# A change to a kernel

A Trainium2 kernel in Tile. Each change is traced through the code before it is run; then its result is given, and at the end why.

## The inputs

From the reference program:

~~~python
D_MODEL = 1024
BATCH = 1
SEQ = 256
DEPTH = 4
DEC_BATCH = 8
DEC_SEQ = 1
PAST_LEN = 2048
PAGE_SIZE = 128
N_MIXERS = 3
N_A = (DEPTH + 2) // 3
N_B = (DEPTH + 1) // 3
N_C = DEPTH // 3
CONV_A_W = 3
POOL_WINDOWS = (2, 4, 8, 16)
N_POOL_GROUPS = len(POOL_WINDOWS)
POOL_GROUP = D_MODEL // N_POOL_GROUPS
POOL_HIST = max(POOL_WINDOWS) - 1
CONV_C_W = 31
C_INNER = D_MODEL
MLP_HIDDEN = 4 * D_MODEL
EPS = 1e-6
kernel_name = "hybrid_conv_pool_conformer_decoder_step"
_first_inputs = setup_inputs
_narrow_inputs = setup_inputs
~~~

The reference program's inputs, by name, type and shape:

~~~text
x_prompt: float32 [1, 256, 1024]
x_sample: float32 [8, 1, 1024]
state_conv_a: float32 [2, 8, 2, 1024]
state_pool: float32 [1, 8, 15, 1024]
state_conv_c: float32 [1, 8, 30, 1024]
norm_mix_g: float32 [4, 1024]
norm_mlp_g: float32 [4, 1024]
norm_final_g: float32 [1024]
a_w_in: float32 [2, 1024, 3072]
a_conv_w: float32 [2, 3, 1024]
a_w_out: float32 [2, 1024, 1024]
b_w_group: float32 [1, 4, 256, 256]
b_scale: float32 [1, 1024]
c_w_pw1: float32 [1, 1024, 2048]
c_b_pw1: float32 [1, 2048]
c_conv_w: float32 [1, 31, 1024]
c_conv_b: float32 [1, 1024]
c_ln_g: float32 [1, 1024]
c_ln_b: float32 [1, 1024]
c_w_pw2: float32 [1, 1024, 1024]
c_b_pw2: float32 [1, 1024]
mlp_w1: float32 [4, 1024, 4096]
mlp_w2: float32 [4, 4096, 1024]
~~~

## The kernel

This version passes the check below.

~~~python
from contextlib import ExitStack
import concourse.bass as bass
import concourse.tile as tile
from concourse import mybir
from concourse._compat import with_exitstack
from concourse.masks import make_identity
F32 = mybir.dt.float32
F32R = mybir.dt.float32r
AF = mybir.ActivationFunctionType
ALU = mybir.AluOpType
D = 1024
NB = D // 128
SEQ = 256
DB = 8
T = SEQ + DB
EPS = 1e-6
HID = 4096
RING = 5
STAGE = 3
@with_exitstack
def decoder_trunk(ctx: ExitStack, tc: tile.TileContext, i, o):
    nc = tc.nc
    P = 128
    const = ctx.enter_context(tc.tile_pool(name="const", bufs=1))
    wst = ctx.enter_context(tc.tile_pool(name="wst", bufs=STAGE))
    wsp = ctx.enter_context(tc.tile_pool(name="wsp", bufs=RING))
    act = ctx.enter_context(tc.tile_pool(name="act", bufs=1))
    tmp = ctx.enter_context(tc.tile_pool(name="tmp", bufs=2))
    io = ctx.enter_context(tc.tile_pool(name="io", bufs=2))
    pmm = ctx.enter_context(tc.tile_pool(name="pmm", bufs=6, space=bass.MemoryType.PSUM))
    pst = ctx.enter_context(tc.tile_pool(name="pst", bufs=1, space=bass.MemoryType.PSUM))
    ptp = ctx.enter_context(tc.tile_pool(name="ptp", bufs=1, space=bass.MemoryType.PSUM))
    ctx.enter_context(tc.manual_schedule())
    ident = const.tile([P, P], F32, name="ident")
    ones = const.tile([P, P], F32, name="ones")
    def unit(w, r0, c0):
        return w[r0:r0 + 1024, c0:c0 + 256].rearrange("(k p) c -> p k c", p=P)
    units = []
    def mixer_units(layer):
        kind = layer % 3
        if kind == 0:
            w, wo = i["a_w_in"][layer // 3], i["a_w_out"][layer // 3]
            for j in range(4):
                for part in (1, 2, 0):
                    units.append(unit(w, 0, part * D + j * 256))
            for j in range(4):
                units.append(unit(wo, 0, j * 256))
        elif kind == 1:
            units.append(i["b_w_group"][0].rearrange("g (k p) e -> p (g k) e", p=P))
        else:
            for j in range(4):
                for part in (1, 0):
                    units.append(unit(i["c_w_pw1"][0], 0, part * D + j * 256))
            for j in range(4):
                units.append(unit(i["c_w_pw2"][0], 0, j * 256))
    def mlp_units(layer):
        for h in range(2):
            for j in range(8):
                units.append(unit(i["mlp_w1"][layer], 0, h * 2048 + j * 256))
            for j in range(4):
                for g in range(2):
                    units.append(unit(i["mlp_w2"][layer], h * 2048 + g * 1024, j * 256))
    for layer in range(4):
        mixer_units(layer)
        mlp_units(layer)
    staged = {}
    split = {}
    background = []
    nxt_load = [0]
    nxt_split = [0]
    taken = [0]
    lo_engine = [nc.vector]
    def load_to(n):
        while nxt_load[0] < min(n, len(units)):
            u = nxt_load[0]
            t = wst.tile([P, 8, 256], F32, tag="wst", name="wst")
            if u == 0:
                nc.sync.dma_start(out=t[:, 0:4], in_=units[u][:, 0:4])
                load_xin(1)
                nc.sync.dma_start(out=t[:, 4:8], in_=units[u][:, 4:8])
            else:
                nc.sync.dma_start(out=t, in_=units[u])
            staged[u] = t
            nxt_load[0] += 1
    def split_to(n):
        while nxt_split[0] < min(n, len(units)):
            u = nxt_split[0]
            nxt_split[0] += 1
            background.extend((u, k) for k in range(0, 8, 2))
    def piece(u, k):
        if k == 0:
            load_to(u + STAGE)
            split[u] = (
                wsp.tile([P, 8, 256], F32R, tag="whi", name="whi"),
                wsp.tile([P, 8, 256], F32R, tag="wlo", name="wlo"),
            )
        st, (hi, lo) = staged[u], split[u]
        nc.scalar.copy(hi[:, k:k + 2], st[:, k:k + 2])
        lo_engine[0].tensor_tensor(
            out=lo[:, k:k + 2], in0=st[:, k:k + 2], in1=hi[:, k:k + 2].bitcast(F32), op=ALU.subtract
        )
        if k == 6:
            staged.pop(u)
    def pump(n):
        n += min(n, max(0, len(background) - 4))
        for _ in range(min(n, len(background))):
            piece(*background.pop(0))
    def next_unit(begun=False):
        u = taken[0]
        taken[0] += 1
        while background and background[0][0] <= u and not begun:
            piece(*background.pop(0))
        split.pop(u - 1, None)
        return split[u]
    def done_units():
        split_to(taken[0] + RING)
    tails = []
    def tick():
        while tails:
            tails.pop(0)()
    later = []
    def run_later(n):
        for _ in range(min(n, len(later))):
            later.pop(0)()
    def mm(ps, w, c, k, xh, xl, n, first, last):
        hi, lo = w
        s = slice(c * P, (c + 1) * P)
        nc.tensor.matmul(ps[:, :n], hi[:, k, s], xh[:, :n], start=first, stop=False)
        nc.tensor.matmul(ps[:, :n], hi[:, k, s], xl[:, :n], start=False, stop=False)
        nc.tensor.matmul(ps[:, :n], lo[:, k, s], xh[:, :n], start=False, stop=last)
    def psum():
        return pmm.tile([P, 512], F32, tag="mm", name="mm")
    nc.gpsimd.memset(ones, 1.0)
    make_identity(nc, ident)
    xin = wsp.tile([P, 2, D], F32, tag="whi", name="xin")
    early = wsp.tile([P, 2, D], F32, tag="wlo", name="early")
    xs, sta = early[:DB, 0], early[:32, 1]
    vrows = io.tile([P, 5, P], F32, tag="io", name="vrows")
    pv = const.tile([P, 424], F32, name="pv")
    def load_xin(h):
        s = slice(h * 512, (h + 1) * 512)
        nc.sync.dma_start(out=xin[:, :, s], in_=i["x_prompt"][0, :, s].rearrange("(b p) d -> p b d", p=P))
    def load_vec(slot, r0, v):
        nc.sync.dma_start(out=vrows[r0:r0 + v.shape[0], slot, :], in_=v)
    def rows(ap):
        return ap.rearrange("l (k p) -> (l k) p", p=P)
    load_xin(0)
    nc.sync.dma_start(out=vrows[0:32, 0, :], in_=rows(i["norm_mix_g"]))
    nc.sync.dma_start(out=xs, in_=i["x_sample"].rearrange("b l d -> (b l) d"))
    load_to(2)
    cw = i["c_conv_w"][0].rearrange("t (k p) -> (t k) p", p=P)
    load_vec(1, 0, i["a_conv_w"].rearrange("l t (k p) -> (l t k) p", p=P))
    load_vec(1, 48, rows(i["norm_mlp_g"]))
    load_vec(1, 80, i["norm_final_g"].rearrange("(k p) -> k p", p=P))
    load_vec(1, 88, rows(i["b_scale"]))
    for r0, name in ((0, "c_b_pw1"), (16, "c_conv_b"), (24, "c_ln_g"), (32, "c_ln_b"), (40, "c_b_pw2")):
        load_vec(2, r0, rows(i[name]))
    load_vec(3, 0, cw[0:128])
    load_vec(4, 0, cw[128:248])
    nc.sync.dma_start(out=sta, in_=i["state_conv_a"].rearrange("l b t d -> (l b t) d"))
    V0 = {"mix": 0, "acw": 32, "mlp": 80, "fin": 112, "bsc": 120, "bpw1": 128, "cb": 144, "lng": 152, "lnb": 160,
          "bpw2": 168, "ccw": 176}
    def col(name, k):
        c = V0[name] + k
        return pv[:, c:c + 1]
    def vectors(slots):
        for slot, n, c0 in slots:
            ps = psum()
            nc.tensor.transpose(ps[:, 0:n], vrows[0:n, slot, :], ident[:n, :n])
            nc.vector.tensor_copy(out=pv[:, c0:c0 + n], in_=ps[:, 0:n])
    xall = act.tile([P, NB, T], F32, name="xall")
    x = [xall[:, k, :] for k in range(NB)]
    xh = [act.tile([P, T + DB], F32R, name=f"xh{k}") for k in range(NB)]
    xl = [act.tile([P, T + DB], F32R, name=f"xl{k}") for k in range(NB)]
    acc = act.tile([P, T], F32, name="acc")
    r = act.tile([P, T], F32, name="r")
    r2 = act.tile([P, T], F32, name="r2")
    def split_x(src, g, h, l):
        if g is None:
            nc.scalar.copy(h, src)
            tails.append(
                lambda: nc.vector.tensor_tensor(out=l, in0=src, in1=h.bitcast(F32), op=ALU.subtract)
            )
        else:
            nc.scalar.activation(h, src, AF.Copy, scale=g)
            tails.append(
                lambda: nc.vector.scalar_tensor_tensor(
                    out=l, in0=src, scalar=g, in1=h.bitcast(F32), op0=ALU.mult, op1=ALU.subtract
                )
            )
    def add_square(k):
        if k == 0:
            nc.scalar.activation(acc, x[k], AF.Square)
        else:
            sq = tmp.tile([P, T], F32, tag="sq", name="sq")
            nc.scalar.activation(sq, x[k], AF.Square)
            nc.gpsimd.tensor_tensor(out=acc, in0=acc, in1=sq, op=ALU.add)
    def x_ready(k, g):
        split_x(x[k], g(k), xh[k][:, :T], xl[k][:, :T])
        add_square(k)
    def rsqrt(v, s, out):
        nc.scalar.activation(s, v, AF.Sqrt)
        nc.vector.reciprocal(out, s)
        nc.vector.tensor_tensor(out=s, in0=out, in1=out, op=ALU.mult)
        nc.vector.scalar_tensor_tensor(out=s, in0=s, scalar=-0.5, in1=v, op0=ALU.mult, op1=ALU.mult)
        nc.vector.scalar_tensor_tensor(out=out, in0=s, scalar=1.5, in1=out, op0=ALU.add, op1=ALU.mult)
    def mean(out, sums):
        nc.vector.tensor_scalar(out=out, in0=sums, scalar1=1.0 / D, scalar2=EPS, op0=ALU.mult, op1=ALU.add)
    def root_tiles(n):
        return (
            tmp.tile([P, n], F32, tag="rv", name="rv", bufs=1),
            tmp.tile([P, n], F32, tag="rs", name="rs", bufs=1),
        )
    def stat_chain():
        ss = pst.tile([P, T], F32, tag="st", name="st")
        nc.tensor.matmul(ss, ones, acc, start=True, stop=True)
        v, s = root_tiles(T)
        mean(v, ss)
        rsqrt(v, s, r)
    def opening_unit(uh, ul, parts=None):
        w = next_unit(parts is not None)
        pss = [psum(), psum()]
        for k in range(NB):
            if parts:
                parts(k)
            elif k == NB - 1:
                tick()
            for c in range(2):
                mm(pss[c], w, c, k, uh[k], ul[k], T, k == 0, k == NB - 1)
        done_units()
        return pss
    def behind(evac, c, ps, flush=False):
        run_later(1)
        rest = evac(c, ps)
        if flush:
            rest()
            tick()
            pump(2)
        else:
            pump(2)
            tick()
            rest()
    def blocks(uh, ul, evac, flush=False):
        w = next_unit()
        for c in range(2):
            ps = psum()
            for k in range(NB):
                mm(ps, w, c, k, uh[k], ul[k], T, k == 0, k == NB - 1)
            if c == 1:
                done_units()
            behind(evac, c, ps, flush and c == 1)
    def opened(pss, evac):
        for c in range(2):
            behind(evac, c, pss[c])
    def wave(n, uh, ul, before):
        ws = [next_unit() for _ in range(n)]
        pss = [psum() for _ in range(2 * n)]
        for k in range(NB):
            before(k)
            for j, ps in enumerate(pss):
                mm(ps, ws[j // 2], j % 2, k, uh[k], ul[k], T, k == 0, k == NB - 1)
        done_units()
        return pss
    def load_x(k):
        ps = psum()
        s = slice(k * P, (k + 1) * P)
        nc.tensor.transpose(ps[:, 0:128], xin[:, 0, s], ident)
        nc.tensor.transpose(ps[:, 128:256], xin[:, 1, s], ident)
        nc.tensor.transpose(ps[:, 256:264], xs[:, s], ident[:DB, :DB])
        nc.vector.tensor_copy(out=x[k], in_=ps[:, :T])
        tick()
        g = col("mix", k)
        nc.scalar.activation(xh[k][:, :T], ps[:, :T], AF.Copy, scale=g)
        tails.append(
            lambda: nc.vector.scalar_tensor_tensor(
                out=xl[k][:, :T], in0=x[k], scalar=g, in1=xh[k][:, :T].bitcast(F32), op0=ALU.mult, op1=ALU.subtract
            )
        )
    apre = [const.tile([P, NB, DB], F32, name=f"apre{l}") for l in range(2)]
    cpre = const.tile([P, NB, DB], F32, name="cpre")
    held = {}
    def prepare_a():
        st = sta
        ps = psum()
        for k in range(NB):
            nc.tensor.transpose(ps[:, k * 32:(k + 1) * 32], st[:, k * P:(k + 1) * P], ident[:32, :32])
        sa = tmp.tile([P, NB, 2, DB, 2], F32, tag="sa", name="sa", bufs=1)
        nc.vector.tensor_copy(out=sa.rearrange("p k l b t -> p (k l b t)"), in_=ps[:, :256])
        for l in range(2):
            part = tmp.tile([P, NB, DB], F32, tag="sp", name="sp", bufs=1)
            for t, dst in ((0, part), (1, apre[l])):
                c0 = V0["acw"] + (l * 3 + t) * 8
                wt = pv[:, c0:c0 + 8].rearrange("p (k o) -> p k o", o=1).to_broadcast([P, NB, DB])
                nc.gpsimd.tensor_tensor(out=dst, in0=sa[:, :, l, :, t], in1=wt, op=ALU.mult)
            nc.gpsimd.tensor_tensor(out=apre[l], in0=apre[l], in1=part, op=ALU.add)
    def selector(name, n, skip, width):
        t = const.tile([n * width, n], F32, name=name)
        nc.gpsimd.memset(t, 1.0)
        nc.gpsimd.affine_select(
            out=t, in_=t, compare_op=ALU.is_ge, fill=0.0, base=-skip, pattern=[[-width, n]], channel_multiplier=1
        )
        nc.gpsimd.affine_select(
            out=t, in_=t, compare_op=ALU.is_ge, fill=0.0, base=width - 1, pattern=[[width, n]], channel_multiplier=-1
        )
        return t
    band = {}
    def pool_bands():
        edge = const.tile([P, 15], F32, name="edge")
        nc.gpsimd.memset(edge, 1.0)
        nc.gpsimd.affine_select(
            out=edge, in_=edge, compare_op=ALU.is_ge, fill=0.0, base=0, pattern=[[1, 15]], channel_multiplier=-1
        )
        count = const.tile([P, 15], F32, name="count")
        for c in range(15):
            nc.gpsimd.affine_select(
                out=edge[:, c:c + 1], in_=edge[:, c:c + 1], compare_op=ALU.not_equal, fill=-float(c), base=-c,
                pattern=[[0, 1]], channel_multiplier=1,
            )
            nc.gpsimd.memset(count[:, c:c + 1], 1.0 / (c + 1.0))
        band["count"] = count
        for g in range(4):
            win = 2 << g
            t = tmp.tile([P, 272], F32, tag="sa", name="bnd", bufs=1)
            full = t[:, 128:272]
            nc.gpsimd.memset(full, 1.0 / win)
            nc.gpsimd.affine_select(
                out=full, in_=full, compare_op=ALU.is_ge, fill=0.0, base=0, pattern=[[1, 144]], channel_multiplier=-1
            )
            nc.gpsimd.affine_select(
                out=full, in_=full, compare_op=ALU.is_ge, fill=0.0, base=win - 1, pattern=[[-1, 144]],
                channel_multiplier=1,
            )
            nc.gpsimd.tensor_tensor(out=t[:, 128:256], in0=t[:, 128:256], in1=ident, op=ALU.subtract)
            nc.gpsimd.tensor_copy(out=t[:, 0:128], in_=t[:, 128:256])
            nc.gpsimd.tensor_copy(out=t[:, 0:win - 1], in_=edge[:, 0:win - 1])
            band[g] = act.tile([P, 272], F32R, tag=f"gs{g}", name=f"band{g}")
            nc.scalar.copy(band[g], t)
            few = const.tile([16, DB], F32, name=f"few{g}")
            nc.gpsimd.memset(few, 0.0)
            for base, value in ((0, 1.0 / win - 1.0), (-8, 1.0 / win)):
                nc.gpsimd.affine_select(
                    out=few, in_=few, compare_op=ALU.not_equal, fill=value, base=base, pattern=[[-1, DB]],
                    channel_multiplier=1,
                )
            band["few", g] = const.tile([16, DB], F32R, name=f"fewr{g}")
            nc.scalar.copy(band["few", g], few)
    def load_b():
        held["b"] = io.tile([120, D], F32, tag="io", name="stb")
        nc.sync.dma_start(out=held["b"], in_=i["state_pool"][0].rearrange("b t d -> (b t) d"))
        held["sel"] = [selector(f"selb{g}", DB, 16 - (2 << g), 15) for g in range(4)]
    def prepare_b():
        st, sel = held.pop("b"), held.pop("sel")
        ps = psum()
        for k in range(NB):
            nc.tensor.matmul(ps[:, k * DB:(k + 1) * DB], st[:, k * P:(k + 1) * P], sel[k // 2], start=True, stop=True)
        bpre = tmp.tile([P, NB, DB], F32, tag="sp", name="bpre", bufs=1)
        nc.vector.tensor_copy(out=bpre.rearrange("p k b -> p (k b)"), in_=ps[:, :64])
        for k in range(NB):
            split_x(bpre[:, k, :], None, xh[k][:, T:], xl[k][:, T:])
        tick()
    def load_c(h):
        if h == 0:
            held["w"] = io.tile([120, D], F32, tag="io", name="wrow")
            for b in range(4):
                nc.sync.dma_start(out=held["w"][30 * b:30 * b + 30, :], in_=i["c_conv_w"][0, 0:30, :])
            held["sel"] = selector("selc", 4, 0, 30)
        st = io.tile([120, D], F32, tag="io", name="stc")
        nc.sync.dma_start(out=st, in_=i["state_conv_c"][0, 4 * h:4 * h + 4].rearrange("b t d -> (b t) d"))
        held["c"] = st
    def prepare_c(h):
        st = held.pop("c")
        nc.gpsimd.tensor_tensor(out=st, in0=st, in1=held["w"], op=ALU.mult)
        def sums():
            ps = psum()
            for k in range(NB):
                nc.tensor.matmul(
                    ps[:, k * 4:(k + 1) * 4], st[:, k * P:(k + 1) * P], held["sel"], start=True, stop=True
                )
            nc.vector.tensor_copy(
                out=cpre[:, :, 4 * h:4 * h + 4], in_=ps[:, :32].rearrange("p (k b) -> p k b", k=NB)
            )
        later.append(sums)
    class RowsOut:
        def __init__(self, finish, scale=None):
            self.finish, self.scale = finish, scale
        def put(self, k, src):
            if k == 0:
                self.t = io.tile([P, D], F32, tag="io", name="rows")
            if k % 4 == 0:
                self.ps = ptp.tile([P, 512], F32, tag="tp", name="tp")
            c = (k % 4) * P
            nc.tensor.transpose(self.ps[:, c:c + P], src, ident)
            if k % 4 == 3:
                dst = self.t[:, (k - 3) * P:(k + 1) * P]
                if self.scale is None:
                    nc.scalar.copy(dst, self.ps)
                else:
                    nc.scalar.activation(dst, self.ps, AF.Copy, scale=self.scale)
            if k == NB - 1:
                self.finish(self.t)
    def add_x(k, ps, ready, bias=None):
        if bias is None:
            nc.vector.tensor_tensor(out=x[k], in0=ps[:, :T], in1=x[k], op=ALU.add)
        else:
            nc.vector.scalar_tensor_tensor(
                out=x[k], in0=ps[:, :T], scalar=bias, in1=x[k], op0=ALU.add, op1=ALU.add
            )
        return lambda: ready(k)
    def hidden(n):
        return (
            [act.tile([P, T], F32R, tag=f"uh{m}", name=f"uh{m}") for m in range(n)],
            [act.tile([P, T], F32R, tag=f"ul{m}", name=f"ul{m}") for m in range(n)],
        )
    def mixer_a(l, ready, parts=None, extra=None):
        uh, ul = hidden(NB)
        def finish(t):
            nc.gpsimd.dma_start(out=o["new_conv_a_prompt"][l, 0], in_=t[118:120, :])
            nc.gpsimd.dma_start(out=o["new_conv_a_sample"][l, :, 1, :], in_=t[120:128, :])
        out_rows = RowsOut(finish)
        cs, zs, chs = {}, {}, {}
        def evac_c(e, ps):
            t1 = tmp.tile([P, T], F32, tag="t1", name="t1")
            nc.vector.tensor_tensor(out=t1, in0=ps[:, :T], in1=r2, op=ALU.mult)
            cs[e] = t1
            return lambda: None
        def evac_h(e, ps):
            ch = tmp.tile([P, 2 + T], F32, tag="ch", name="ch", bufs=3)
            nc.gpsimd.memset(ch[:, 0:2], 0.0)
            nc.vector.tensor_tensor(out=ch[:, 2:2 + T], in0=ps[:, :T], in1=cs.pop(e), op=ALU.mult)
            z = tmp.tile([P, T], F32, tag="z", name="z")
            def more():
                for t in (1, 0):
                    nc.vector.scalar_tensor_tensor(
                        out=z[:, :SEQ], in0=ch[:, t:t + SEQ], scalar=col("acw", (l * 3 + t) * 8 + e),
                        in1=z[:, :SEQ], op0=ALU.mult, op1=ALU.add,
                    )
                nc.gpsimd.tensor_tensor(out=z[:, SEQ:], in0=z[:, SEQ:], in1=apre[l][:, e, :], op=ALU.add)
                nc.gpsimd.tensor_tensor(out=z, in0=z, in1=r, op=ALU.mult)
            def rest():
                nc.scalar.activation(z, ch[:, 2:2 + T], AF.Copy, scale=col("acw", (l * 3 + 2) * 8 + e))
                tails.append(more)
            zs[e] = z
            chs[e] = ch
            return rest
        def evac_b(e, ps):
            later.append(lambda ch=chs.pop(e): out_rows.put(e, ch[:, 2 + T - P:2 + T]))
            u = tmp.tile([P, T], F32, tag="u", name="u")
            nc.vector.tensor_tensor(out=u, in0=ps[:, :T], in1=zs.pop(e), op=ALU.mult)
            return lambda: split_x(u, None, uh[e], ul[e])
        for j in range(4):
            for part in (evac_c, evac_h, evac_b):
                ev = lambda c, ps: part(2 * j + c, ps)
                if j == 0 and part is evac_c:
                    pss = opening_unit(xh, xl, parts)
                    if extra:
                        extra()
                    stat_chain()
                    nc.vector.tensor_tensor(out=r2, in0=r, in1=r, op=ALU.mult)
                    opened(pss, ev)
                else:
                    blocks(xh, xl, ev, j == 3 and part is evac_b)
        pss = opening_unit(uh, ul)
        opened(pss, lambda c, ps: add_x(c, ps, ready))
        for j in range(1, 4):
            blocks(uh, ul, lambda c, ps: add_x(2 * j + c, ps, ready), j == 3)
    def mixer_b(g_mix, ready):
        wh, wl = next_unit()
        spans = [(0, 128), (128, 128), (T - DB, 16)]
        y, yh, yl = {}, {}, {}
        def products(h):
            for b, (c0, n) in enumerate(spans):
                ps = y[h, b] = psum()
                for g in (2 * h, 2 * h + 1):
                    dst = ps[:n, (g % 2) * 256:(g % 2) * 256 + 256]
                    for k in (2 * g, 2 * g + 1):
                        a, al = xh[k][:, c0:c0 + n], xl[k][:, c0:c0 + n]
                        nc.tensor.matmul(dst, a, wh[:, k], start=k == 2 * g, stop=False)
                        nc.tensor.matmul(dst, a, wl[:, k], start=False, stop=False)
                        nc.tensor.matmul(dst, al, wh[:, k], start=False, stop=k == 2 * g + 1)
        ss = pst.tile([P, T], F32, tag="st", name="st")
        rb = const.tile([P, 4], F32, name="rb")
        v, s = root_tiles(4)
        nc.gpsimd.memset(v, 1.0)
        products(0)
        for c, (c0, n) in enumerate([(0, 128), (128, 128), (T - 128, 128), (T - DB, DB)]):
            nc.tensor.matmul(ss[:n, c:c + 1], acc[:, c0:c0 + n], ones[:, 0:1], start=True, stop=True)
        tick()
        mean(v[:, 0:3], ss[:, 0:3])
        mean(v[:DB, 3:4], ss[:DB, 3:4])
        rsqrt(v, s, rb)
        products(1)
        done_units()
        keep = []
        for k in range(NB):
            t = act.tile([P, P], F32, tag=f"u{'hl'[k % 2]}{12 + k // 2}", name=f"keep{k}")
            nc.gpsimd.tensor_tensor(out=t, in0=x[k][:, T - P:T], in1=g_mix(k).to_broadcast([P, P]), op=ALU.mult)
            keep.append(t)
        def rows_split(g):
            for b, (c0, n) in enumerate(spans):
                src = y[g // 2, b][:n, (g % 2) * 256:(g % 2) * 256 + 256]
                scale = rb[:n, (0, 1, 3)[b]:(0, 1, 3)[b] + 1]
                h = yh[g, b] = act.tile([P, 256], F32R, tag=f"uh{3 * g + b}", name=f"yh{3 * g + b}")[:n]
                l = yl[g, b] = act.tile([P, 256], F32R, tag=f"ul{3 * g + b}", name=f"yl{3 * g + b}")[:n]
                nc.scalar.activation(h, src, AF.Copy, scale=scale)
                nc.vector.scalar_tensor_tensor(
                    out=l, in0=src, scalar=scale, in1=h.bitcast(F32), op0=ALU.mult, op1=ALU.subtract
                )
        pooled = {}
        def pool(e):
            g, c = divmod(e, 2)
            ps = pooled[e] = psum()
            s = slice(c * P, (c + 1) * P)
            m = band[g]
            groups = (
                [(ps[:, 0:128], 0, m[:, 0:128])],
                [(ps[:, 128:256], 1, m[:, 128:256]), (ps[:, 128:144], 0, m[:, 256:272])],
                [(ps[:, 256:264], 2, band["few", g])],
            )
            for group in groups:
                steps = [(dst, y_[g, b][:, s], rhs) for dst, b, rhs in group for y_ in (yh, yl)]
                for n, (dst, lhs, rhs) in enumerate(steps):
                    nc.tensor.matmul(dst, lhs, rhs, start=n == 0, stop=n == len(steps) - 1)
        def put(e):
            ps = pooled.pop(e)
            n = (2 << (e // 2)) - 1
            nc.vector.tensor_tensor(out=ps[:, 0:n], in0=ps[:, 0:n], in1=band["count"][:, 0:n], op=ALU.mult)
            nc.vector.scalar_tensor_tensor(
                out=x[e], in0=ps[:, :T], scalar=col("bsc", e), in1=x[e], op0=ALU.mult, op1=ALU.add
            )
            tick()
            ready(e)
        rows_split(0)
        rows_split(1)
        pool(0)
        pool(1)
        put(0)
        rows_split(2)
        put(1)
        pool(2)
        pool(3)
        rows_split(3)
        for e in (2, 3):
            put(e)
            pool(e + 2)
        for e in (4, 5):
            put(e)
            pool(e + 2)
        def finish(t):
            nc.gpsimd.dma_start(out=o["new_pool_prompt"][0, 0], in_=t[105:120, :])
            nc.gpsimd.dma_start(out=o["new_pool_sample"][0, :, 14, :], in_=t[120:128, :])
        out_rows = RowsOut(finish, rb[:, 2:3])
        def before(k):
            if k in (1, 2):
                put(k + 5)
            if k == 3:
                tick()
            if k > 3:
                out_rows.put(2 * k - 8, keep[2 * k - 8])
                out_rows.put(2 * k - 7, keep[2 * k - 7])
        return wave(2, xh, xl, before)
    PE0 = 5
    wd = {}
    def prepare_taps():
        taps = pv[:, V0["ccw"]:V0["ccw"] + 248].rearrange("p (t e) -> p t e", e=8)[:, :, PE0:]
        wd["h"] = const.tile([P, 31, NB - PE0], F32R, name="wdh")
        wd["l"] = const.tile([P, 31, NB - PE0], F32, name="wdl")
        nc.scalar.copy(wd["h"], taps)
        nc.vector.tensor_tensor(out=wd["l"], in0=taps, in1=wd["h"].bitcast(F32), op=ALU.subtract)
        bias = pv[:, V0["cb"]:V0["cb"] + 8].rearrange("p (k o) -> p k o", o=1).to_broadcast([P, NB, DB])
        nc.gpsimd.tensor_tensor(out=cpre, in0=cpre, in1=bias, op=ALU.add)
    def mixer_c(ready):
        lo_engine[0] = nc.gpsimd
        def finish(t):
            nc.gpsimd.dma_start(out=o["new_conv_c_prompt"][0, 0], in_=t[90:120, :])
            nc.gpsimd.dma_start(out=o["new_conv_c_sample"][0, :, 29, :], in_=t[120:128, :])
        out_rows = RowsOut(finish)
        dt = [act.tile([P, T], F32, tag=f"uh{NB + e}", name=f"d{e}") for e in range(NB)]
        gb = [act.tile([P, 30 + T], F32, tag=f"ul{NB + e}", name=f"gb{e}") for e in range(NB)]
        zs = const.tile([P, NB, DB], F32, name="zs")
        zb, gh, gl, sg = {}, {}, {}, {}
        todo = {}
        last = [None]
        def z(e):
            return zb[e // 2][:, (e % 2) * SEQ:(e % 2 + 1) * SEQ] if e < PE0 else zb[e][:, :SEQ]
        def do_taps(n, even=False):
            for _ in range(n):
                free = [e for e in todo if todo[e]]
                if not free:
                    return
                others = [e for e in free if e != last[0]] or free
                e = max(others, key=lambda e: len(todo[e])) if even else min(others)
                last[0] = e
                t = todo[e].pop(0)
                nc.vector.scalar_tensor_tensor(
                    out=z(e), in0=gb[e][:, t:t + SEQ], scalar=col("ccw", t * 8 + e), in1=z(e),
                    op0=ALU.mult, op1=ALU.add,
                )
        diags, made = {}, [0]
        taps = [(e, t) for e in range(PE0, NB) for t in range(31)]
        def make_diag():
            n = made[0]
            if n == len(taps):
                return
            made[0] += 1
            e, t = taps[n]
            d = act.tile([P, 2, P], F32R, tag=f"u{'hl'[n % 2]}{n // 2 % 8}", name=f"diag{n}")
            nc.scalar.activation(d[:, 0], ident, AF.Copy, scale=wd["h"][:, t, e - PE0:e - PE0 + 1].bitcast(F32))
            low = wd["l"][:, t, e - PE0:e - PE0 + 1]
            if n % 3 == 2:
                nc.scalar.activation(d[:, 1], ident, AF.Copy, scale=low)
            else:
                nc.gpsimd.tensor_tensor(out=d[:, 1], in0=ident, in1=low.to_broadcast([P, P]), op=ALU.mult)
            diags[e, t] = d
        def sample_sum(e):
            t1 = tmp.tile([P, DB], F32, tag="zs", name="zs1")
            nc.gpsimd.tensor_tensor(
                out=t1, in0=gb[e][:, 30 + SEQ:], in1=col("ccw", 30 * 8 + e).to_broadcast([P, DB]), op=ALU.mult
            )
            nc.gpsimd.tensor_tensor(out=zs[:, e, :], in0=t1, in1=cpre[:, e, :], op=ALU.add)
        def evac_g(e, ps):
            t1 = tmp.tile([P, T], F32, tag="t1", name="t1")
            nc.vector.tensor_tensor(out=t1, in0=ps[:, :T], in1=r, op=ALU.mult)
            sg[e] = tmp.tile([P, T], F32, tag="u", name="u")
            do_taps(6)
            return lambda: nc.scalar.activation(sg[e], t1, AF.Sigmoid, bias=col("bpw1", 8 + e))
        def evac_a(e, ps):
            t1 = tmp.tile([P, T], F32, tag="t1", name="t1")
            nc.vector.tensor_tensor(out=t1, in0=ps[:, :T], in1=r, op=ALU.mult)
            nc.gpsimd.memset(gb[e][:, 0:30], 0.0)
            nc.vector.scalar_tensor_tensor(
                out=gb[e][:, 30:], in0=t1, scalar=col("bpw1", e), in1=sg.pop(e), op0=ALU.add, op1=ALU.mult
            )
            later.append(lambda: out_rows.put(e, gb[e][:, 30 + T - P:]))
            def rest():
                if e < PE0:
                    if e % 2 == 0:
                        zb[e // 2] = psum()
                    nc.scalar.activation(
                        z(e), gb[e][:, 30:30 + SEQ], AF.Identity, scale=col("ccw", 30 * 8 + e), bias=col("cb", e)
                    )
                    todo[e] = list(range(30))
                else:
                    gh[e] = act.tile([P, 30 + SEQ], F32R, tag=f"gs{2 * (e - PE0)}", name=f"gh{e}")
                    gl[e] = act.tile([P, 30 + SEQ], F32R, tag=f"gs{2 * (e - PE0) + 1}", name=f"gl{e}")
                    nc.scalar.copy(gh[e], gb[e][:, :30 + SEQ])
                    tails.append(
                        lambda: nc.vector.tensor_tensor(
                            out=gl[e], in0=gb[e][:, :30 + SEQ], in1=gh[e].bitcast(F32), op=ALU.subtract
                        )
                    )
                    for _ in range(4):
                        make_diag()
                sample_sum(e)
                do_taps(5)
            return rest
        for j in range(4):
            for part in (evac_g, evac_a):
                ev = lambda c, ps: part(2 * j + c, ps)
                if j == 0 and part is evac_g:
                    pss = opening_unit(xh, xl)
                    stat_chain()
                    opened(pss, ev)
                else:
                    blocks(xh, xl, ev)
        tick()
        def conv_step(e, t):
            if t == 0:
                zb[e] = psum()
            while (e, t) not in diags:
                make_diag()
            ps, d = zb[e], diags.pop((e, t))
            a, al = gh[e][:, t:t + SEQ], gl[e][:, t:t + SEQ]
            nc.tensor.matmul(ps[:, :SEQ], d[:, 0], a, start=t == 0, stop=False)
            nc.tensor.matmul(ps[:, :SEQ], d[:, 0], al, start=False, stop=False)
            nc.tensor.matmul(ps[:, :SEQ], d[:, 1], a, start=False, stop=t == 30)
            make_diag()
        mu = tmp.tile([P, T], F32, tag="mu", name="mu", bufs=1)
        some = 2
        def first_mean():
            ss = pst.tile([P, T], F32, tag="st", name="st")
            for e in range(some):
                nc.scalar.copy(dt[e][:, :SEQ], z(e))
                nc.gpsimd.tensor_copy(out=dt[e][:, SEQ:], in_=zs[:, e, :])
                nc.tensor.matmul(ss, ones, dt[e], start=e == 0, stop=e == some - 1)
            return ss
        sums = {}
        def apart(e, n):
            if e < PE0:
                nc.vector.tensor_tensor(out=dt[e][:, :SEQ], in0=z(e), in1=mu[:, :SEQ], op=ALU.subtract)
            else:
                nc.vector.scalar_tensor_tensor(
                    out=dt[e][:, :SEQ], in0=z(e), scalar=col("cb", e), in1=mu[:, :SEQ], op0=ALU.add, op1=ALU.subtract
                )
            nc.gpsimd.tensor_tensor(out=dt[e][:, SEQ:], in0=zs[:, e, :], in1=mu[:, SEQ:], op=ALU.subtract)
            sq = tmp.tile([P, T], F32, tag="sq", name="sq")
            nc.scalar.activation(sq, dt[e], AF.Square)
            if n == 0:
                sums["d"] = ptp.tile([P, 512], F32, tag="tp", name="tp")
                sums["q"] = pst.tile([P, T], F32, tag="st", name="st")
            nc.tensor.matmul(sums["d"][:, :T], ones, dt[e], start=n == 0, stop=n == NB - 1)
            nc.tensor.matmul(sums["q"], ones, sq, start=n == 0, stop=n == NB - 1)
        total, done, found = sum(len(v) for v in todo.values()), 0, None
        aparts = 0
        for n, (e, t) in enumerate(taps):
            conv_step(e, t)
            if n % 8 == 0:
                pump(1)
                run_later(1)
            want = total * (n + 1) // len(taps)
            do_taps(want - done, not (todo[0] or todo[1]))
            done = want
            if found is None:
                if n >= 30 and not (todo[0] or todo[1]):
                    found, ss = n, first_mean()
            elif n == found + 8:
                nc.vector.tensor_scalar_mul(mu, ss, 1.0 / (P * some))
            elif n in (found + 14, found + 20):
                apart(aparts, aparts)
                aparts += 1
        run_later(NB)
        for n, e in enumerate((5, 6, 2, 3, 4, 7)):
            apart(e, n + 2)
        pump(len(background))
        lo_engine[0] = nc.vector
        v, s = root_tiles(T)
        rz = tmp.tile([P, T], F32, tag="rz", name="rz", bufs=1)
        m2 = tmp.tile([P, T], F32, tag="sq", name="m2")
        nc.vector.tensor_scalar_mul(mu, sums["d"][:, :T], 1.0 / D)
        nc.scalar.activation(m2, sums["d"][:, :T], AF.Square, scale=1.0 / D)
        mean(v, sums["q"])
        nc.vector.tensor_tensor(out=v, in0=v, in1=m2, op=ALU.subtract)
        rsqrt(v, s, rz)
        for e in range(NB):
            nc.gpsimd.tensor_tensor(out=dt[e], in0=dt[e], in1=mu, op=ALU.subtract)
        uh, ul = hidden(NB)
        st = {}
        def normed(e):
            nc.vector.tensor_tensor(out=dt[e], in0=dt[e], in1=rz, op=ALU.mult)
            s = tmp.tile([P, T], F32, tag="sgm", name="sgm", bufs=3)
            nc.scalar.activation(s, dt[e], AF.Sigmoid, scale=col("lng", e), bias=col("lnb", e))
            nc.scalar.activation(dt[e], dt[e], AF.Identity, scale=col("lng", e), bias=col("lnb", e))
            st[e] = s
        def gated(e):
            s = st.pop(e)
            nc.vector.tensor_tensor(out=dt[e], in0=dt[e], in1=s, op=ALU.mult)
            split_x(dt[e], None, uh[e], ul[e])
        def before(k):
            if k == 0:
                normed(0)
                normed(1)
                gated(0)
            if k + 2 < NB:
                normed(k + 2)
            tick()
            if k + 1 < NB:
                gated(k + 1)
        pss = wave(3, uh, ul, before)
        for e, ps in enumerate(pss):
            behind(lambda c, ps: add_x(c, ps, ready, col("bpw2", c)), e, ps)
        blocks(uh, ul, lambda c, ps: add_x(6 + c, ps, ready, col("bpw2", 6 + c)), True)
    def mlp(ready, tasks={}, opening=None):
        for h in range(2):
            uh, ul = hidden(2 * NB)
            def evac(m, ps):
                t1 = tmp.tile([P, T], F32, tag="t1", name="t1")
                nc.vector.scalar_tensor_tensor(
                    out=t1, in0=ps[:, :T], scalar=0.0, in1=r, op0=ALU.max, op1=ALU.mult
                )
                def rest():
                    u = tmp.tile([P, T], F32, tag="u", name="u")
                    nc.scalar.activation(u, t1, AF.Square)
                    split_x(u, None, uh[m], ul[m])
                return rest
            j = 0
            while j < 8:
                for task in tasks.get((h, j), ()):
                    task()
                if h == 0 and j == 0:
                    pss = opening or opening_unit(xh, xl)
                    stat_chain()
                    for m, ps in enumerate(pss):
                        behind(evac, m, ps)
                    j += len(pss) // 2
                else:
                    blocks(xh, xl, lambda c, ps: evac(2 * j + c, ps))
                    j += 1
            def summed(e, ps):
                if h == 1:
                    return add_x(e, ps, ready)
                nc.vector.tensor_tensor(out=x[e], in0=ps[:, :T], in1=x[e], op=ALU.add)
                return lambda: None
            for j in range(4):
                ps2 = [psum(), psum()]
                for g in range(2):
                    w = next_unit()
                    for c in range(2):
                        for k in range(NB):
                            kk = g * NB + k
                            mm(ps2[c], w, c, k, uh[kk], ul[kk], T, kk == 0, kk == 15)
                        if c == 1:
                            done_units()
                        if g == 0:
                            behind(lambda c, ps: lambda: None, c, None)
                        else:
                            behind(summed, 2 * j + c, ps2[c], h == 1 and j == 3 and c == 1)
    def gains(name, layer):
        return lambda k: x_ready(k, lambda e: col(name, layer * 8 + e))
    warm = psum()
    for n in range(7):
        nc.tensor.matmul(warm[:, 0:128], ones, ones, start=True, stop=True)
    vectors([(0, 32, 0)])
    for k in range(4):
        load_x(k)
    tick()
    for n in range(3):
        nc.tensor.matmul(warm[:, 0:128], ones, ones, start=True, stop=True)
    split_to(RING)
    for n in range(2):
        piece(*background.pop(0))
    def first_parts(k):
        if k in (2, 3):
            load_x(2 * k)
            load_x(2 * k + 1)
            tick()
            piece(*background.pop(0))
    def pass_states():
        nc.gpsimd.dma_start(out=o["new_conv_a_sample"][:, :, 0, :], in_=i["state_conv_a"][:, :, 1, :])
        nc.gpsimd.dma_start(out=o["new_pool_sample"][0, :, 0:14, :], in_=i["state_pool"][0, :, 1:15, :])
        nc.gpsimd.dma_start(out=o["new_conv_c_sample"][0, :, 0:29, :], in_=i["state_conv_c"][0, :, 1:30, :])
    def after_first():
        for n in range(4):
            piece(*background.pop(0))
        for k in range(NB):
            add_square(k)
        vectors([(1, 96, 32), (2, 48, 128), (3, 128, 176), (4, 120, 304)])
        prepare_a()
    mixer_a(0, gains("mlp", 0), first_parts, after_first)
    mlp(gains("mix", 1), {(0, 1): [pass_states], (0, 2): [load_b, pool_bands], (1, 4): [prepare_b]})
    opening = mixer_b(lambda k: col("mix", 8 + k), gains("mlp", 1))
    mlp(
        gains("mix", 2),
        {(1, 0): [lambda: load_c(0)], (1, 3): [lambda: prepare_c(0)], (1, 5): [lambda: load_c(1)],
         (1, 7): [lambda: prepare_c(1), lambda: later.append(prepare_taps)]},
        opening,
    )
    mixer_c(gains("mlp", 2))
    mlp(gains("mix", 3))
    mixer_a(1, gains("mlp", 3))
    starts = [0, 128, T - P]
    back, ys = {}, []
    def to_rows(k):
        h, c = divmod(k, 4)
        if k == 0:
            ys.extend(io.tile([P, D], F32, tag="io", name=f"ys{b}") for b in range(2))
            ys.append(wst.tile([P, 2, D], F32, tag="wst", name="ys2")[:, 0])
        for b, c0 in enumerate(starts):
            if c == 0:
                back[h, b] = psum()
            nc.tensor.transpose(back[h, b][:, c * P:(c + 1) * P], x[k][:, c0:c0 + P], ident)
            if k == 3:
                nc.scalar.copy(ys[b][:, 0:512], back[h, b])
    def last_ready(k):
        add_square(k)
        nc.scalar.activation(x[k], x[k], AF.Copy, scale=col("fin", k))
        later.append(lambda: to_rows(k))
    mlp(last_ready)
    ss = pst.tile([P, T], F32, tag="st", name="st")
    for b, c0 in enumerate(starts):
        nc.tensor.matmul(ss[:, b:b + 1], acc[:, c0:c0 + P], ones[:, 0:1], start=True, stop=True)
    run_later(NB)
    rt = tmp.tile([P, 3], F32, tag="rt", name="rt", bufs=1)
    v, s = root_tiles(3)
    mean(v, ss[:, 0:3])
    rsqrt(v, s, rt)
    for b in range(3):
        scale = rt[:, b:b + 1]
        nc.vector.tensor_scalar_mul(ys[b][:, 0:512], ys[b][:, 0:512], scale)
        nc.scalar.activation(ys[b][:, 512:1024], back[1, b], AF.Copy, scale=scale)
        if b < 2:
            nc.sync.dma_start(out=o["y_prompt"][0, b * P:(b + 1) * P], in_=ys[b])
        else:
            nc.scalar.dma_start(out=o["y_sample"].rearrange("b l d -> (b l) d"), in_=ys[b][120:128, :])
_INS = ['x_prompt', 'x_sample', 'state_conv_a', 'state_pool', 'state_conv_c', 'norm_mix_g', 'norm_mlp_g',
        'norm_final_g', 'a_w_in', 'a_conv_w', 'a_w_out', 'b_w_group', 'b_scale', 'c_w_pw1', 'c_b_pw1', 'c_conv_w',
        'c_conv_b', 'c_ln_g', 'c_ln_b', 'c_w_pw2', 'c_b_pw2', 'mlp_w1', 'mlp_w2']
_OUTS = [('y_prompt', (1, 256, 1024)), ('y_sample', (8, 1, 1024)), ('new_conv_a_prompt', (2, 1, 2, 1024)),
         ('new_conv_a_sample', (2, 8, 2, 1024)), ('new_pool_prompt', (1, 1, 15, 1024)),
         ('new_pool_sample', (1, 8, 15, 1024)), ('new_conv_c_prompt', (1, 1, 30, 1024)),
         ('new_conv_c_sample', (1, 8, 30, 1024))]
def kernel(**inputs):
    import numpy as _np
    import concourse.bacc as _bacc
    import concourse.tile as _tile
    from concourse import mybir as _mybir
    from concourse.bass_utils import run_bass_kernel_spmd as _run
    nc = _bacc.Bacc("TRN2", target_bir_lowering=False, num_devices=1)
    arrays, ins, outs = {}, {}, {}
    for name in _INS:
        a = _np.ascontiguousarray(inputs[name])
        arrays[f"in_{name}_dram"] = a
        ins[name] = nc.dram_tensor(f"in_{name}_dram", a.shape, _mybir.dt.from_np(a.dtype), kind="ExternalInput").ap()
    for name, shape in _OUTS:
        outs[name] = nc.dram_tensor(f"out_{name}_dram", shape, _mybir.dt.float32, kind="ExternalOutput").ap()
    with _tile.TileContext(nc) as tc:
        decoder_trunk(tc, ins, outs)
    r = _run(nc, [arrays], core_ids=[0])
    return tuple(r.results[0][f"out_{name}_dram"] for name, _ in _OUTS)
~~~

## The check

Each version is built for the chip and then run in the instruction-level simulator with its race detector on. The run must end, and the outputs must be finite and agree with the reference within bounds. A version can fail by a data race, a semaphore race, a deadlock, NaN or inf, wrong values, a read of memory that it has not written, or a refusal by the build. The simulator fills memory that was never written with NaN and refuses most reads of bytes that still belong to an earlier tile. Tile gives a tile its slot at its first write; tiles of one tag take their slots in the order in which the code first writes them, while other ready work may be reordered; a deadlock over slots is found when the kernel is built.

## Change 1, to the kernel above

~~~diff
--- before.py
+++ after.py
@@ -119,6 +119,7 @@
         while tails:
             tails.pop(0)()
     later = []
+    lag = [0]
     def run_later(n):
         for _ in range(min(n, len(later))):
             later.pop(0)()
@@ -230,7 +231,8 @@
         done_units()
         return pss
     def behind(evac, c, ps, flush=False):
-        run_later(1)
+        if len(later) > lag[0]:
+            run_later(1)
         rest = evac(c, ps)
         if flush:
             rest()
@@ -574,7 +576,9 @@
             nc.gpsimd.dma_start(out=o["new_conv_c_prompt"][0, 0], in_=t[90:120, :])
             nc.gpsimd.dma_start(out=o["new_conv_c_sample"][0, :, 29, :], in_=t[120:128, :])
         out_rows = RowsOut(finish)
-        dt = [act.tile([P, T], F32, tag=f"uh{NB + e}", name=f"d{e}") for e in range(NB)]
+        run_later(len(later))
+        lag[0] = 3
+        dt = {}
         gb = [act.tile([P, 30 + T], F32, tag=f"ul{NB + e}", name=f"gb{e}") for e in range(NB)]
         zs = const.tile([P, NB, DB], F32, name="zs")
         zb, gh, gl, sg = {}, {}, {}, {}
@@ -588,7 +592,7 @@
                 if not free:
                     return
                 others = [e for e in free if e != last[0]] or free
-                e = max(others, key=lambda e: len(todo[e])) if even else min(others)
+                e = max(others, key=lambda e: len(todo[e])) if even and last[0] == 2 else min(others)
                 last[0] = e
                 t = todo[e].pop(0)
                 nc.vector.scalar_tensor_tensor(
@@ -597,13 +601,18 @@
                 )
         diags, made = {}, [0]
         taps = [(e, t) for e in range(PE0, NB) for t in range(31)]
+        def diag_tag(n):
+            if n < NB:
+                return f"uh{NB + n}"
+            n -= NB
+            return f"u{'hl'[n % 2]}{n // 2 % 8}"
         def make_diag():
             n = made[0]
             if n == len(taps):
                 return
             made[0] += 1
             e, t = taps[n]
-            d = act.tile([P, 2, P], F32R, tag=f"u{'hl'[n % 2]}{n // 2 % 8}", name=f"diag{n}")
+            d = act.tile([P, 2, P], F32R, tag=diag_tag(n), name=f"diag{n}")
             nc.scalar.activation(d[:, 0], ident, AF.Copy, scale=wd["h"][:, t, e - PE0:e - PE0 + 1].bitcast(F32))
             low = wd["l"][:, t, e - PE0:e - PE0 + 1]
             if n % 3 == 2:
@@ -648,7 +657,8 @@
                             out=gl[e], in0=gb[e][:, :30 + SEQ], in1=gh[e].bitcast(F32), op=ALU.subtract
                         )
                     )
-                    for _ in range(4):
+                if e > 0:
+                    for _ in range(4 if e < 4 else 3):
                         make_diag()
                 sample_sum(e)
                 do_taps(5)
@@ -677,6 +687,8 @@
         mu = tmp.tile([P, T], F32, tag="mu", name="mu", bufs=1)
         some = 2
         def first_mean():
+            for e in range(NB):
+                dt[e] = act.tile([P, T], F32, tag=f"uh{NB + e}", name=f"d{e}")
             ss = pst.tile([P, T], F32, tag="st", name="st")
             for e in range(some):
                 nc.scalar.copy(dt[e][:, :SEQ], z(e))
@@ -699,7 +711,7 @@
                 sums["q"] = pst.tile([P, T], F32, tag="st", name="st")
             nc.tensor.matmul(sums["d"][:, :T], ones, dt[e], start=n == 0, stop=n == NB - 1)
             nc.tensor.matmul(sums["q"], ones, sq, start=n == 0, stop=n == NB - 1)
-        total, done, found = sum(len(v) for v in todo.values()), 0, None
+        total, done = sum(len(v) for v in todo.values()), 0
         aparts = 0
         for n, (e, t) in enumerate(taps):
             conv_step(e, t)
@@ -709,19 +721,20 @@
             want = total * (n + 1) // len(taps)
             do_taps(want - done, not (todo[0] or todo[1]))
             done = want
-            if found is None:
-                if n >= 30 and not (todo[0] or todo[1]):
-                    found, ss = n, first_mean()
-            elif n == found + 8:
+            if n == 34:
+                ss = first_mean()
+            if n == 42:
                 nc.vector.tensor_scalar_mul(mu, ss, 1.0 / (P * some))
-            elif n in (found + 14, found + 20):
-                apart(aparts, aparts)
-                aparts += 1
+            for at, e in ((48, 0), (52, 1), (58, 5), (72, 6), (80, 2)):
+                if n == at:
+                    apart(e, aparts)
+                    aparts += 1
         run_later(NB)
-        for n, e in enumerate((5, 6, 2, 3, 4, 7)):
-            apart(e, n + 2)
+        for n, e in enumerate((3, 4, 7)):
+            apart(e, n + aparts)
         pump(len(background))
         lo_engine[0] = nc.vector
+        lag[0] = 0
         v, s = root_tiles(T)
         rz = tmp.tile([P, T], F32, tag="rz", name="rz", bufs=1)
         m2 = tmp.tile([P, T], F32, tag="sq", name="m2")
~~~

### Trace

1. The diff, hunk by hunk.
- `lag = [0]`: a Python threshold.
- `behind`: one `later` task runs only if `len(later) > lag[0]`.
- `mixer_c` head: `later` is emptied, `lag` becomes 3, and `dt` becomes an empty dict. It was eight tiles on tags uh8..uh15.
- `do_taps`: the choice of `e` in `even` mode.
- `diag_tag`: diags 0..7 go to uh8..uh15, later ones to uh0..7/ul0..7.
- `rest` in `evac_a`: diags are made for e=1..7 instead of 5..7.
- `first_mean`: `dt` tiles are made here, on uh8..uh15.
- Conv loop: fixed indices 34, 42, 48, 52, 58, 72, 80; `lag` returns to 0.

2. Emptying `later`. Could `prepare_taps` come after a diag that reads `wd`? It is appended at (1,7), after `prepare_c(1)` appends `sums`. The two `behind` calls of block 7 run both, and `run_later(len(later))` would catch anything left. So `wd` and `cpre` are written before `make_diag` and `sample_sum`. Closed.

3. The delayed `put` calls. With lag 3, `evac_a` appends one task per e.
- j=0 and j=1 leave 4 queued.
- j=2 runs put(0) and put(1).
- j=3 runs put(2) and put(3).
- Puts 4..7 remain for n=0, 8, 16, 24, where `run_later(1)` has no threshold.

They stay in order, so `self.t` and `self.ps` exist when used. The `ptp` slot (bufs=1) is taken by put(0), then put(4), then `sums["d"]` at n=48, after the copy of put(7). `gb[e]` is not overwritten. Closed by the order of k.

4. Are z(0) and z(1) complete when `apart` reads them at 48 and 52? Before the loop, `do_taps(5)` runs eight times (40). `do_taps(6)` runs in `evac_g` for e=2..7 (36), giving 76 of 150. By a5, about 29 and 25 taps are done on e=0 and e=1; g6 and g7 finish both. About 16 fall on later e, and `total` is 74.

z(2): every second tap now goes to e=2, because `last[0] != 2` selects `min(others)`. About 22 taps remain on it, so about 44 calls are needed. At n=80 `want` = 74*81//93 = 64. z(2) is complete. Convs 5 and 6 end at n=30 and n=61, before 58 and 72. z(3), z(4) and z(7) come after the loop. Values close.

5. The `apart` flags. `aparts` counts 0..4 inside the loop; afterwards 3, 4, 7 get n+5 = 5, 6, 7. So `start` falls on the first and `stop` on the eighth, with each e once. The `st` tile of `first_mean` is last read at n=42, before `sums["q"]` at 48. The shift `mu` is subtracted consistently and corrected later. Closed.

6. Space and tags. A diag is 2*128*4 = 1024 bytes; the tags uh8..uh15 already hold 264*4 = 1056. No growth. `dt` takes uh8..uh15 from n=34 on, each tile at its first write, after diags 0..7 were last read by convs 0..7. Closed.

7. Diag slots before the loop. `rest` makes 4 each for e=1,2,3 and 3 each for e=4..7: 12+12 = 24. Diags 0..7 take uh8..15. Diag 8 has n=0 after the subtraction, so uh0; diag 9 takes ul0; diag 23 takes ul7. These are 24 distinct slots, and the previous owners are the finished MLP hidden tiles. Closed for this phase.

8. Diag slots in the loop. `conv_step` still ends with `make_diag()`, so step n creates diag n+24. Diag 24: 24-8 = 16, giving `uh` and 8%8 = 0, tag uh0. Its owner is diag 8, read by conv step 8. The write of diag 24 is therefore issued after conv step 0 but must wait for conv step 8. In general diag n+24 waits for conv step n+8, up to diag 93 at n=69.

Before the change 12 diags were ready and all 16 slots rotated: diag n+12 replaced diag n-4, already read in program order. Now the wait always points eight steps forward.

9. Does a forward wait close a cycle? PE convs n+1..n+8 use diags already made, so the wait is satisfiable provided PE needs nothing queued behind the waiting write on ScalarE or GpSimd. The Trainium skill, on PSUM, states that the ScalarE, VectorE and GpSimdE queues are strict FIFO.
- Puts 4..7: only the transposes run on PE. The `ptp` copy that put(4) waits for was queued before the loop. Closed.
- VectorE taps wait for no diag. Closed.

10. n=34. `conv_step` 34 issues diag 58 (58-8 = 50: uh, 25%8 = 1, uh1), owned by diag 42. `nc.scalar.activation(d[:, 0], ident, ...)` waits for conv step 42. Next on ScalarE comes `nc.scalar.copy(dt[e][:, :SEQ], z(e))`. GpSimd's `tensor_copy` into `dt[e][:, SEQ:]` also follows its own diag writes. Then PE has `nc.tensor.matmul(ss, ones, dt[e], ...)`, ahead of convs 35..42.

In written order: the ss matmul waits for the copy, the copy sits behind diag 58, diag 58 waits for conv 42, and conv 42 sits behind the ss matmul. That is a closed ring.

11. Can reordering open it? Moving the `dt` copy ahead of the blocked diag writes on ScalarE and GpSimd would break the ring, as no data dependence forces diag 58 before `dt`. However, the body runs under `tc.manual_schedule()`, which points to written order. How far the scheduler departs from it is not printed, so some doubt remains.

12. Later places. The `apart` matmuls at 48, 52 and 58 depend on ScalarE `Square` results issued behind diags 72, 76 and 82, so the same ring forms there. At n=72 and 80 no diag remains to be issued, but diag 93 waits only for conv 77, and the n=72 `Square` sits behind it: once more the same shape.

13. Weighing. Values, accumulation flags, space and `later` order close. The fault is a lookahead of 24 over a 16-slot rotation, which makes ScalarE wait on a conv that PE reaches only after a matmul needing that same ScalarE queue. In written order it is certain, met first as a slot deadlock at build or as a hang. The forecast is deadlock, with a pass possible only if the scheduler moves the copies forward.

Verdict before the run: it deadlocks (chance of passing: 27 in 100).

### Result

The version deadlocked.

~~~text
DeadlockException: Deadlock detected!
Tile wst_8312 (needed by I-8313, InstDMACopy from kernel.py::82) is waiting for a slot of tag 'wst' (without tag= or offset=, a tile's tag is its name) of pool 'wst' (bufs=3); all of that tag's slots are held by wst_7288, wst_7381, wst_8297.
Tile diag51_7611 (needed by I-7612, InstActivation from kernel.py::616) is waiting for a slot of tag 'ul5' of pool 'act' (bufs=1); all of that tag's slots are held by diag35_7497.
If the tiles on a line above must be live at the same time, raise bufs= for their tag or give some of them another tag.
  line 917, in kernel: with _tile.TileContext(nc) as tc:
~~~

## Trying a fix

Step 10 found this ring. Line two shows its first blocked write: diag51 (I-7612, slot ul5), issued after conv step 27, needs diag35 released by conv 35, behind the n=34 `ss` matmul. The `wst` line is likely downstream. `make_diag()` in `conv_step` must wait for its slot's reader.

~~~diff
--- before.py
+++ after.py
@@ -684,5 +684,6 @@
             nc.tensor.matmul(ps[:, :SEQ], d[:, 0], al, start=False, stop=False)
             nc.tensor.matmul(ps[:, :SEQ], d[:, 1], a, start=False, stop=t == 30)
-            make_diag()
+            if made[0] <= (e - PE0) * 31 + t + 16:
+                make_diag()
         mu = tmp.tile([P, T], F32, tag="mu", name="mu", bufs=1)
         some = 2
~~~

Steps 0 to 7 make no diag; step 8 makes diag 24, and from there step n makes diag n+16, whose slot owner n was just read. Diag 92 comes at step 76, so every conv finds its diag. This opens the rings at 34, 48, 52, 58, 72 and 80 alike. The 24 early diags and late `dt` stay, space is unchanged, and the tap recount gives z(2) complete before 80. A hidden second slot wait is the remaining risk. Chance of passing: 88 in 100.

The patched version passed the check.

The run confirms that the deadlock is gone and that no second fault showed; the patched version was not run on a chip. The patch cures the fault. It gives up part of the lookahead: steps 0 to 7 make no diag, and from step 8 it is 16 instead of 24. The forecast's "the rings at 34, 48, 52, 58, 72 and 80" counts one too many: the last diag, 92, waited for conv 76, which precedes the matmuls at 80.

## Why change 1 failed

The rule comes from the message: a tile waits while "all of that tag's slots are held", and `act` has `bufs=1`. Over the 16 rotating tags, from diag 24 on, the write of diag m waits for conv m−16, and all that is queued behind it on ScalarE waits too. That is harmless until PE needs some of that queued work before conv m−16: the `ss` matmul does, so diag51 is the first write that cannot go on. Before the change the same unconditional `make_diag()` was safe, because only 12 diags were ready.

On a chip. The build stops while the instructions are being ordered, so no program exists and nothing reaches a chip.

The trace in hindsight. Steps 9 and 10 decided it, with the right ring.

Step 4, "About 22 taps remain on it, so about 44 calls": ten are done on e=2, so 20 remain and about 39 calls suffice.

Step 8, "up to diag 93 at n=69": `taps` has 93 entries, so the last is diag 92, at n=68. Step 12, "diag 93 waits only for conv 77": diag 92, conv 76.

Step 11 left reordering open; the result settles that it does not open the ring. The later rings of step 12 are absent from the patched version.

To carry over. When a change makes more tiles ahead of a loop that rotates them over fixed single-slot tags, compare the lookahead with the number of tags. If it is larger, check whether anything that the reading engine must do before the old tile's last read needs work queued behind the waiting write.
